# A change to a kernel

A Trainium2 kernel in raw Bass. Each change is traced through the code before it is run; then its result is given, and at the end why.

## The inputs

From the reference program:

~~~python
D_MODEL = 1024
BATCH = 1
SEQ = 256
DEPTH = 2
POOL_WINDOWS = (2, 4, 8, 16)
POOL_GROUP = 128
POOL_WIDTH = POOL_GROUP * len(POOL_WINDOWS)
ATTN_HEADS = 8
HEAD_DIM = 64
ATTN_WIDTH = ATTN_HEADS * HEAD_DIM
MOBA_BLOCK = 256
MOBA_TOPK = 3
Q_CHUNK = 64
RNN_BLOCKS = 10
RNN_BLOCK = 128
RNN_WIDTH = RNN_BLOCKS * RNN_BLOCK
RNN_CONV = 4
RG_C = 8.0
D_FF = 2816
FFN_CONV = 3
EPS = 1e-6
NEG_INF = -1e30
N_EVEN = (DEPTH + 1) // 2
N_ODD = DEPTH // 2
PLE_DIM = 256
Q_BLOCK = 128
MLA_HEADS = 8
MLA_Q_RANK = 256
MLA_KV_RANK = 128
MLA_NOPE = 64
MLA_ROPE = 32
MLA_V = 64
ROPE_THETA = 10000.0
DIFF_HEADS = 4
DIFF_QK = 64
DIFF_V = 128
WIN_HEADS = 8
WIN_KV_HEADS = 2
WIN_GROUP = WIN_HEADS // WIN_KV_HEADS
WIN_HEAD_DIM = 64
WINDOW = 128
N_ALIBI = DIFF_HEADS + WIN_HEADS
N_BRANCH = 3
BRANCH_WIDTH = 512
CONV_WIDTH = 3
IN_COLS = sum(IN_SPLITS)
_drawn_inputs = setup_inputs
def setup_inputs(seed=0):
    out = dict(first_inputs(seed))
    for name, value in second_inputs(seed + 1).items():
        if name != "x":
            out[name + "_2"] = value
    return out
def setup_inputs(seed=0):
    import zlib
    import numpy as np
    out = dict(_drawn_inputs(seed))
    spreads = {}
    factors = {'pa_q_gain': 4.505,
     'pa_k_gain': 4.939,
     'rg_b_a': 8.0,
     'rg_b_x': 8.0,
     'ffn_conv_b': 3.988,
     'g_q_lora_2': 8.0,
     'g_kv_lora_2': 8.0,
     'g_mla_q_2': 8.0,
     'g_mla_k_2': 8.0,
     'g_diff_q_2': 3.311,
     'g_diff_k_2': 3.445,
     'lam_q1_2': 9.197,
     'lam_q2_2': 8.0,
     'lam_k2_2': 5.05,
     'g_diff_out_2': 3.131,
     'g_win_q_2': 8.0,
     'g_win_k_2': 8.0,
     'conv_b_2': 5.702,
     'g_ple_2': 2.692,
     'g_ple_in_2': 7.198}
    for name, (base, spread) in spreads.items():
        noise = np.random.default_rng([zlib.crc32(name.encode()), seed]).standard_normal(out[name].shape)
        drawn = base * np.exp(spread * noise) if base else spread * noise
        out[name] = jnp.asarray(drawn.astype(out[name].dtype))
    for name, factor in factors.items():
        out[name] = (out[name] * factor).astype(out[name].dtype)
    return out
~~~

## The kernel

This version passes the check below. Parts that the changes do not touch are left out, as marked.

~~~python
from contextlib import ExitStack
import concourse.bass as bass
from concourse import mybir
ALU = mybir.AluOpType
ACT = mybir.ActivationFunctionType
AX = mybir.AxisListType
F32 = mybir.dt.float32
F32R = mybir.dt.float32r
I32 = mybir.dt.int32
P = 128
S = 256
D = 1024
DT = D // P
# ... lines 14 to 37 left out
def kind(stage):
    return stage.rstrip("01") if stage != "pa" else "pa"
def unit_bases():
    at, out = 0, {}
# ... lines 42 to 55 left out
    at, out = 0, {}
# ... lines 57 to 60 left out
def build(nc, W, XT, CON, CON0, VEC, PW, RW, PE_T, POSR, POSC, LAM, OUT, stages=STAGES):
# ... lines 62 to 65 left out
    with ExitStack() as ctx:
# ... lines 67 to 70 left out
        bank = [ctx.enter_context(nc.psum_tensor(f"bank{i}", [P, 512], F32)) for i in range(8)]
        raw = sb("raw", [P, NRAW, UW])
        w_hi = sb("w_hi", [P, NW, UW], F32R)
        esink = sb("esink", [P, 8, 2])
        w_lo = sb("w_lo", [P, NW, UW], F32R)
        x = sb("x", [P, DT, S])
        hf = sb("hf", [P, DT, S])
        sq = sb("sq", [P, DT, S])
        crs = sb("crs", [P, 3, S])
# ... lines 80 to 90 left out
        qk = sb("qk", [P, 25, S])
        val = sb("val", [P, 9 * S])
        lg = sb("lg", [P, 2, 512])
        pt = sb("pt", [P, 2, 512])
# ... lines 95 to 99 left out
        sums = sb("sums", [P, 24, 2])
        nsink = small[:, 1:9]
        rec = sb("rec", [P, 4, 2])
        dtmp = crs[:, 0].rearrange("p (a n) -> p a n", a=2)
# ... lines 104 to 107 left out
        hr = (crs[:, 0], crs[:, 1], lg[:, 1, 0:S])
# ... lines 109 to 119 left out
        def c_(name):
            a, w = con_at[name]
            return con[:, a:a + w]
# ... lines 123 to 127 left out
        names = """con_in gain_in vec_in pos_in pa_in pool_in rg_in pe_in out_done
            setup geo_trig geo_ready lam_exp rgc_act rgc_ready
            pick_in spread_in mask_in picked hi_done lo_done w_used
            x_up sq_ready sq_sum st_done rms_done rinv_done hhi_done h_ready scaled
            acc_done br_up mg_up ple_ev h2hi h2_ready
# ... lines 133 to 138 stand in the diff
            emb_ev est_sum est_done erms pehi pe_ready
            first_hi first_lo second_hi second_lo
            act_chain dve_chain pool_chain""".split()
        sems = {n: sem(n) for n in names}
# ... lines 143 to 145 left out
        def plus(c, i, k):
            return c if i is None else i * k + c
# ... lines 148 to 165 left out
        hys = [s for s in used if kind(s) == "hy"]
        atts = [s for s in used if kind(s) in ("pa", "hy")]
        ffs = [s for s in used if kind(s) in ("ffn", "hf")]
        ffs_hf = [s for s in used if kind(s) == "hf"]
        causals = [s for s in used if kind(s) == "ffn"]
        ples = [s for s in used if kind(s) == "ple"]
        def ff_base(s):
            return B[s] + (kind(s) == "hf")
        def stored(n):
            if "pa" in used and B["pa"] <= n < B["pa"] + UNITS["pa"]:
                return first + B["pa"] + PA_ORDER[n - B["pa"]]
            for a in ffs:
                u = n - ff_base(a)
                if kind(a) == "hf" and -1 <= u <= 32:
# ... lines 180 to 184 left out
            if "rg" in used and B["rg"] <= n < B["rg"] + UNITS["rg"]:
                return first + B["rg"] + RG_STORED.index(RG_ORDER[n - B["rg"]])
            for a in hys:
# ... lines 188 to 190 left out
        def scaled_before(s):
            return sum(SCALED[kind(a)] for a in used[:used.index(s)])
# ... lines 193 to 196 left out
        def parts_late(s, step):
            return kind(s) == "hf" or step == FF_STEPS - 1
        LAST = {"pa": [11], "ffn": [32], "rg": [14], "hf": [0, 33], "hy": [26, 28, 30, 34], "ple": [3]}
        gemms = [(s, j) for s in used for j in range(len(LAST[kind(s)]))]
        def ples_of(s):
            return ffs_hf.index(s)
        def acc_ready(eng, s, j, b):
            if b < 3:
                eng.wait_ge(sems["acc_done"], 3 * gemms.index((s, j)) + b + 1)
            else:
                eng.wait_ge(sems["w_used"], B[s] + LAST[kind(s)][j] + 1)
        def acc_free(eng, s, j, b):
            i = gemms.index((s, j))
            if i:
                ps, pj = gemms[i - 1]
                if kind(s) == "hf" and j:
# ... lines 213 to 215 left out
                elif kind(ps) == "hy" and pj < 3:
                    eng.wait_ge(sems["br_up"], 12 * hys.index(ps) + 4 * pj + b + 1)
                elif kind(ps) == "ple":
                    eng.wait_ge(sems["ple_ev"], 4 * ples.index(ps) + b + 1)
                else:
# ... lines 221 to 227 stand in the diff
            return slice(qt * S, (qt + 1) * S)
        def turned(s, qt, kt):
            at = P * (qt + kt) if kind(s) == "pa" else kt * S + qt * P
            return slice(at, at + P)
        def tiles_of(s, qt):
            return range(qt + 1) if kind(s) == "pa" else range(2)
        def total(s, what):
            n = 0
            for a in atts:
                if a == s:
                    break
                n += PLAN[kind(a)][what]
            return n
        def spread_bank(s, k):
# ... lines 242 to 245 left out
            return bank[2 + (total(s, "pairs") + k) % 4]
        def group_turns(s):
            return 4 if kind(s) == "pa" else 10
        def group_of(s, e):
            return bank[e % 4] if e < group_turns(s) else bank[(total(s, "groups") + e) % 2]
        def group_ready(eng, s, e):
# ... lines 252 to 254 left out
            elif e in (7, 8, 10, 11, 12):
                eng.wait_ge(sems["grp_done"], total(s, "parts") + {7: 1, 8: 2, 10: 3, 11: 4, 12: 5}[e])
            else:
                eng.wait_ge(sems["w_used"], ub + {9: 7, 13: 8, 14: 9, 15: 10, 16: 11, 17: 12}.get(e, e - 5) + 1)
        def scale_no(s, e):
            es = [0, 1, 2, 3] if kind(s) == "pa" else [0, 1, 2, 3, 4, 5, 6, 14, 15]
            return scaled_before(s) + es.index(e) + 1 if e in es else None
        def att_maps(s):
            out = []
            if kind(s) == "pa":
                for h in range(8):
                    p = 64 * (h % 2)
                    out.append(dict(q=[(h // 2, p, 64)], k=[(4 + h // 2, p, 64)], dist="causal", slope=2.0 ** -(h + 1),
                                    v=("pa", h), g=h // 4, slot=h % 4, w=64, sink=None, col=h))
                return out
            al = [2.0 ** (-8.0 * (i + 1) / 12) for i in range(12)]
            for h, m in ((0, 0), (1, 0), (0, 1), (1, 1), (2, 0), (3, 0), (2, 1), (3, 1)):
                t, p = 2 * m + h // 2, 64 * (h % 2)
                out.append(dict(q=[(t, p, 64)], k=[(4 + t, p, 64)], dist="plain", slope=al[8 + h],
                                v=("diff", h), g=h, slot=m, w=128, sink=None, col=2 * h + m))
# ... lines 275 to 286 stand in the diff
            o, w = {"pa": ((h // 4) * 512 + kt * 256 + (h % 4) * 64, 64),
                    "diff": ((h // 2) * 512 + kt * 256 + (h % 2) * 128, 128),
                    "mla": (1024 + kt * 512 + h * 64, 64), "win": (2048 + kt * 128 + h * 64, 64)}[which]
            return val[:, o:o + w]
        def ended(s, i):
            ms = att_maps(s)
# ... lines 293 to 299 stand in the diff
            return both[::-1] if kind(s) == "pa" else both
        def use_no(s, what):
            n = total(s, "maps") + total(s, "opairs")
            for i in range(PLAN[kind(s)]["maps"] + 1):
                for u in uses(s, i):
# ... lines 305 to 310 stand in the diff
            return pair(hf, p) if p < 4 else pair(qk, p - 4)
        cq = ot[:].rearrange("p a (b n) -> p (a b) n", b=2)
        block = ctx.enter_context(nc.Block())
        @block.sync
        def _(sp):
# ... lines 316 to 329 left out
            for n in range(NRAW, N_UNITS):
                sp.wait_ge(sems["lo_done"], n - NRAW + 1)
                sp.dma_start(raw[:, n % NRAW], W[stored(n)]).then_inc(raw_in[n % NRAW], 16)
                if n == NRAW:
                    for g in range(4):
                        rows = slice(32 * g, 32 * g + 32)
# ... lines 336 to 340 left out
                elif n == NRAW + 1:
# ... lines 342 to 344 left out
                elif n == NRAW + 2:
                    sp.dma_start(posr, POSR.broadcast_to([P, S])).then_inc(sems["pos_in"], 16)
                    sp.dma_start(posc, POSC).then_inc(sems["pos_in"], 16)
                    sp.dma_start(lamv, LAM.broadcast_to([P, 8 * 64])).then_inc(sems["pos_in"], 16)
# ... lines 349 to 356 left out
        def _(act):
            state = {"split": 2}
            link = Chain(act, "act_chain")
            def split(n0, i=None):
# ... lines 361 to 363 left out
                nc.scalar.activation(w_hi[:, n0 % NW], raw[:, n0 % NRAW], ACT.Copy).then_inc(sems["hi_done"], 1)
# ... lines 365 to 382 left out
            def norm(s, between=None):
# ... lines 384 to 389 left out
                else:
                    nc.scalar.activation(odr[:, 0, 0:1], eps, ACT.Copy)
                    act.wait_ge(first_in, 16)
                    nc.scalar.activation(w_hi[:, 0, 0:UW // 2], raw[:, 0, 0:UW // 2], ACT.Copy).then_inc(sems["first_hi"], 1)
# ... lines 394 to 397 left out
                    nc.scalar.activation(w_hi[:, 0, UW // 2:], raw[:, 0, UW // 2:], ACT.Copy).then_inc(sems["hi_done"], 1)
# ... lines 399 to 401 left out
                    nc.scalar.activation(w_hi[:, 1, 0:UW // 2], raw[:, 1, 0:UW // 2], ACT.Copy).then_inc(sems["second_hi"], 1)
                    act.wait_ge(raw_in[1], 16)
                    nc.scalar.activation(w_hi[:, 1, UW // 2:], raw[:, 1, UW // 2:], ACT.Copy).then_inc(sems["hi_done"], 1)
# ... lines 405 to 417 left out
            def ffn(s):
# ... lines 419 to 421 left out
                T = qk[:, 0:4, :]
# ... lines 423 to 428 left out
                def step(s0, i=None):
# ... lines 430 to 463 left out
                    nc.scalar.activation(pair(y_hi[:, y_slot(s0)], 0), pair(qk, 3), ACT.Copy).then_inc(sems["yhi"], 1)
# ... lines 465 to 490 left out
            def evacuate(s, e, dst, square=None, src=slice(0, 512)):
# ... lines 492 to 501 left out
                if square is not None:
                    last = nc.scalar.activation(square, b[:, src], ACT.Square)
                last.then_inc(sems["in_ev"], 1)
            def token_values(s, e, o, src=0, w=256):
# ... lines 506 to 508 left out
                for kt in range(2):
                    last = nc.scalar.activation(val[:, o + kt * w:o + (kt + 1) * w], b[:, src + kt * w:src + (kt + 1) * w],
                                                ACT.Copy, scale=rinv_t[:, S + kt:S + kt + 1])
                return last
            def set_slot(s, k):
                q = total(s, "pairs") + k
# ... lines 515 to 517 left out
            def set_root(s, j, dim, count):
                act.wait_ge(sems["hst_mm"], total(s, "pairs") + count)
                half = slice((j == 2) * S, (j == 2) * S + S)
                nc.scalar.activation(hr[j], bank[6][:, half], ACT.Sqrt, bias=eps, scale=1.0 / dim)\
                    .then_inc(sems["hroot"], 1)
            def turn(s, u):
                n = use_no(s, u)
                act.wait_ge(sems["pt_done"], n + 1)
                src = bank[6 + n % 2][:]
                if u[0] == "map":
                    w = 3 * P if kind(s) == "pa" else 4 * P
                    nc.scalar.activation(pt[:, u[1] % 2, 0:w], src[:, 0:w], ACT.Copy).then_inc(sems["pt_ev"], 1)
                elif kind(s) == "hy" and u[1] < 2:
                    nc.scalar.activation(ot_tiles(s, u[1]), src, ACT.Copy, scale=v_(f"g_dout{s[-1]}"))\
                        .then_inc(sems["pt_ev"], 1)
                else:
                    nc.scalar.activation(ot_tiles(s, u[1]), src, ACT.Copy).then_inc(sems["pt_ev"], 1)
            def softmax(s, i):
                m, n = att_maps(s)[i], total(s, "maps") + i
                act.wait_ge(sems["lp_done"], n + 1)
                for qt in range(2):
                    p = lg[:, i % 2, q_keys(s, qt)]
                    if m["dist"]:
                        src, sc = p, -1.0
                    else:
                        src, sc = bank[4 + i % 2][:, qt * S:(qt + 1) * S], 1.0
                    if m["sink"] is not None:
                        h = m["sink"]
                        nc.scalar.activation(esink[:, h, qt:qt + 1], v_(f"sink{s[-1]}", h), ACT.Exp,
                                             bias=nm[:, i, qt:qt + 1])
                    last = nc.scalar.activation(p, src, ACT.Exp, bias=nm[:, i, qt:qt + 1], scale=sc,
                                                accum_out=sums[:, m["col"], qt:qt + 1])
# ... lines 550 to 561 stand in the diff
                    if kind(s) == "hy" and i == n - 2:
                        branch_input(s, 0)
                        branch_input(s, 1)
# ... lines 565 to 570 stand in the diff
                                turn(s, u)
                    if i < n and not early and (i or kind(s) == "pa"):
                        softmax(s, i)
                    if kind(s) == "pa" and i == 7:
                        pooled(s, 0)
                    if kind(s) == "hy" and i == 9:
                        act.wait_ge(sems["od_ss"], hys.index(s) + 1)
                        nc.scalar.activation(odr[:], odss[:], ACT.Sqrt, bias=eps, scale=1.0 / 128)\
                            .then_inc(sems["od_root"], 1)
                    if kind(s) == "pa" and i == 5:
                        turn(s, ("pair", 0))
                        act.wait_ge(sems["pt_ev"], use_no(s, ("pair", 0)) + 1)
                        act.wait_ge(sems["w_used"], B[s] + 8)
                        to_h(s, hf, 2)
                    held = (9, n - 1) if kind(s) == "hy" else (5,)
# ... lines 586 to 589 left out
            def to_h(s, src, j):
                nc.scalar.activation(pair(h_hi, j), pair(src, j), ACT.Copy).then_inc(sems["h2hi"], 1)
            def pooled(s, j):
                act.wait_ge(sems["vec_in"], 16)
                act.wait_ge(sems["pm_done"], j + 1)
                for t in range(2):
                    last = nc.scalar.activation(hf[:, 2 * j + t], bank[4 + j][:, t * S:(t + 1) * S], ACT.Copy,
# ... lines 597 to 599 left out
                to_h(s, hf, j)
            def pa(s):
# ... lines 602 to 616 left out
                turn(s, ("pair", 1))
                act.wait_ge(sems["pt_ev"], use_no(s, ("pair", 1)) + 1)
# ... lines 619 to 626 left out
            def rg(s):
# ... lines 628 to 630 left out
                def scaled(u):
                    act.wait_ge(sems["scaled"], c0 + RG_SCALED.index(u) + 1)
# ... lines 633 to 647 left out
                for k in range(RG_STEPS):
                    hb = lambda t, c: rgh[:, 16 * k + 8 * t + c:16 * k + 8 * t + c + 1]
                    col = lambda v, t: v[:, 2 * k + t:2 * k + t + 1]
# ... lines 651 to 686 left out
            def hy(s):
# ... lines 688 to 693 left out
                for e in (2, 3, 4, 5):
                    after(ub + e)
                    if e == 3:
                        act.wait_ge(sems["cst_done"], 2 * L + 2)
                        for j, (dim, w) in enumerate(((256, 0), (128, 1))):
                            nc.scalar.activation(crs[:, j], bank[6][:, j * S:(j + 1) * S], ACT.Sqrt, bias=eps,
# ... lines 700 to 702 left out
                nc.scalar.activation(y_hi[:, 0].rearrange("p a n -> p (a n)"), ot[:, 0], ACT.Copy)
                nc.scalar.activation(y_hi[:, 1, 0], ot[:, 1, 0:S], ACT.Copy).then_inc(sems["chi"], 1)
# ... lines 705 to 725 left out
                b = bank[(total(s, "groups") + 15) % 2]
                nc.scalar.activation(qk[:, 12], b[:, 0:S], ACT.Copy)
# ... lines 728 to 733 left out
                after(ub + 12)
                attention(s, {2 * j + 1: ub + 13 + j for j in range(12)})
                act.dma_start(val[:, 0:512], PE_T[int(c)]).then_inc(sems["pe_in"], 16)
                act.wait_ge(sems["in_ev"], total(s, "groups") + 30)
# ... lines 738 to 747 stand in the diff
                for j in range(4):
                    act.wait_ge(sems["mg_up"], 4 * L + j + 1)
                    to_h(s, sq, j)
                after(ub + 30)
                act.wait_ge(sems["pe_in"], 16 * (L + 1))
                nc.scalar.activation(y_hi[:, 1].rearrange("p a n -> p (a n)"), val[:, 0:512], ACT.Copy).then_inc(sems["pehi"], 1)
                for n in range(31, 34):
                    after(ub + n)
            def ple(s):
                L, ub = ples.index(s), B[s]
                norm(s)
                after(ub + 1)
                i = used.index(s) + 1
                for b in range(4):
                    act.wait_ge(sems["scaled"], scaled_before(s) + b + 1)
                    nc.scalar.activation(pair(wide, 8 + b), bank[b][:], ACT.Sigmoid).then_inc(sems["ple_ev"], 1)
                    if i < len(used):
                        if b == 1:
                            after(ub + 2)
                        elif b == 2:
# ... lines 768 to 770 left out
            def hf_(s):
                L = ples_of(s)
                def embedding():
                    for b in range(4):
                        acc_ready(act, s, 0, b)
                        for t in range(2):
                            nc.scalar.activation(wide[:, 2 * b + t], bank[b][:, t * S:(t + 1) * S], ACT.Copy,
# ... lines 778 to 781 left out
                nc.scalar.activation(crs[:, 1], bank[3][:, 0:S], ACT.Sqrt, bias=eps, scale=1.0 / D).then_inc(sems["erms"], 1)
                ffn(s)
            act.wait_ge(sems["setup"], 1)
            for s in used:
# ... lines 786 to 791 left out
                else:
                    {"pa": pa, "rg": rg, "hy": hy, "hf": hf_, "ple": ple}[k](s)
        @block.vector
        def _(dve):
# ... lines 796 to 821 left out
            def norm(s, between=None):
# ... lines 823 to 844 left out
                V.tensor_tensor(sq[:, 0], sq[:, 0], sq[:, 1], ALU.add).then_inc(sems["sq_sum"], 1)
# ... lines 846 to 851 left out
                V.reciprocal(rinv_t[:, 0:w], rinv_t[:, 0:w]).then_inc(sems["rinv_done"], 1)
# ... lines 853 to 860 left out
            def evacuate(s, e, dst):
                group_ready(dve, s, e)
                z = group_of(s, e)[:].rearrange("p (a n) -> p a n", a=2)
                V.tensor_tensor(dst, z, rinv.unsqueeze(1).broadcast_to([P, 2, S]), ALU.mult).then_inc(sems["in_ev"], 1)
# ... lines 865 to 870 left out
            def update(s, j):
                for b in range(4):
                    acc_ready(dve, s, j, b)
                    V.tensor_tensor(pair(x, b), pair(x, b), bank[b][:], ALU.add).then_inc(sems["x_up"], 1)
                    onward(s, b)
            def embedding(s):
# ... lines 877 to 880 left out
                V.tensor_tensor(wide[:, 8], wide[:, 8], wide[:, 9], ALU.add).then_inc(sems["est_sum"], 1)
            def ffn(s):
# ... lines 883 to 885 left out
                T = qk[:, 0:4, :]
# ... lines 887 to 968 left out
            def geometry(part):
                A, K = geo[:, 2], geo[:, 3]
                if part == 0:
# ... lines 972 to 981 left out
                    V.tensor_reduce(lamt[:, 0:4], lamp, AX.X, ALU.add).then_inc(sems["lam_exp"], 1)
# ... lines 983 to 990 left out
                else:
                    V.tensor_tensor(c_("win_mask"), c_("win_mask"), pair(geo, 0), ALU.add)
            def cosines():
                dve.wait_ge(sems["geo_trig"], 2)
                link(V.tensor_tensor(half_sin, half_sin, half_sin, ALU.mult))
                V.tensor_scalar(geo[:, 2], half_sin, -2.0, 1.0, ALU.mult, ALU.add).then_inc(sems["geo_ready"], 1)
                dve.wait_ge(sems["geo_ready"], 1)
                dve.wait_ge(sems["lam_exp"], 2)
                for a in range(2):
                    link(V.tensor_tensor(lamt[:, 8 + a:9 + a], lamt[:, 4 + 2 * a:5 + 2 * a], lamt[:, 5 + 2 * a:6 + 2 * a],
                                         ALU.subtract))
                    link(V.tensor_scalar(lamt[:, 8 + a:9 + a], lamt[:, 8 + a:9 + a], LAM0[a], None, ALU.add))
            def set_scale(s, j):
                dve.wait_ge(sems["hroot"], total(s, "sets") + j + 1)
                V.reciprocal(hr[j], hr[j]).then_inc(sems["hr_ready"], 1)
            def head_norm(s, k, tiles, gains):
                q = total(s, "pairs") + k
# ... lines 1008 to 1012 left out
            def logits(s, i):
                m, n = att_maps(s)[i], total(s, "maps") + i
                dve.wait_ge(sems["s_done"], n + 1)
                src = bank[4 + i % 2]
                if m["dist"]:
                    if i >= 2:
                        dve.wait_ge(sems["pt_done"], use_no(s, ("map", i - 2)) + 1)
                    w = 3 * P if m["dist"] == "causal" else 4 * P
                    d = {"causal": pa_con[:, 0:w], "win": c_("win_mask"),
# ... lines 1022 to 1024 left out
                    if m["dist"] == "causal":
                        for qt in range(2):
                            red = V.tensor_reduce(nm[:, i, qt:qt + 1], lg[:, i % 2, q_keys(s, qt)], AX.X, ALU.min)
                    else:
                        red = V.tensor_reduce(nm[:, i], lg[:, i % 2].rearrange("p (a n) -> p a n", a=2), AX.X, ALU.min)
                    if m["sink"] is not None:
                        link(red)
                        red = V.tensor_scalar(nm[:, i], nm[:, i], nsink[:, m["sink"]:m["sink"] + 1], None, ALU.min)
                else:
                    red = V.tensor_reduce(nm[:, i], src[:].rearrange("p (a n) -> p a n", a=2), AX.X, ALU.max, negate=True)
                red.then_inc(sems["lp_done"], 1)
            def outputs(s, g):
                K, ms = kind(s), att_maps(s)
# ... lines 1038 to 1053 stand in the diff
                        last = V.tensor_tensor(dst[:, q], src[:, q], rec[:, 0:4, q].unsqueeze(2).broadcast_to([P, 4, 64]),
                                               ALU.mult)
                    last.then_inc(sems["o_ev"], 1)
                    return
                h, L = g, hys.index(s)
                link(V.tensor_scalar(rec[:, 1], rec[:, 1], lamt[:, 8 + int(s[-1]):9 + int(s[-1])], None, ALU.mult))
                for q in range(2):
                    last = V.tensor_scalar(dtmp[:, q], O[:, q * S + 128:q * S + 256], rec[:, 1, q:q + 1], None, ALU.mult)
                link(last)
                od = ot[:, h // 2].rearrange("p (q h d) -> p q h d", q=2, h=2)[:, :, h % 2]
                for q in range(2):
                    last = V.scalar_tensor_tensor(out=od[:, q], in0=O[:, q * S:q * S + 128], scalar=rec[:, 0, q:q + 1],
                                                  in1=dtmp[:, q], op0=ALU.mult, op1=ALU.subtract)
                last.then_inc(sems["od_free"], 1)
                dve.wait_ge(sems["od_free"], 4 * L + h + 1)
                for q in range(2):
                    link(V.tensor_tensor(dtmp[:, q], od[:, q], od[:, q], ALU.mult))
# ... lines 1071 to 1076 stand in the diff
                    .then_inc(sems["h2_ready"], 1)
            def attention(s, fillers):
                n = PLAN[kind(s)]["maps"]
                logits(s, 0)
                logits(s, 1)
                if kind(s) == "hy":
# ... lines 1083 to 1088 left out
                    pg = lambda t: v_("pa_gain", t)
                    head_norm(s, 2, (2, 3), (pg(2), pg(3)))
                    head_norm(s, 3, (6, 7), (pg(6), pg(7)))
                    after(B[s] + 4)
# ... lines 1093 to 1098 stand in the diff
                        evacuate(s, *fillers[i][1:])
                    if kind(s) == "pa" and i == 5:
                        low_heads(s, 0, 2)
                    if i + 2 < n:
                        logits(s, i + 2)
                    if kind(s) == "hy" and i == 11:
                        L = hys.index(s)
                        dve.wait_ge(sems["od_root"], L + 1)
                        link(V.reciprocal(odr[:], odr[:]))
                        link(V.tensor_scalar(odr[:], odr[:], 1.0 - LAM0[int(s[-1])], None, ALU.mult))
                        for p in range(2):
                            for q in range(2):
                                o = ot[:, p].rearrange("p (q h d) -> p q h d", q=2, h=2)[:, q]
                                last = V.tensor_tensor(o, o, odr[:, 2 * p:2 * p + 2, q].unsqueeze(2)
                                                       .broadcast_to([P, 2, 128]), ALU.mult)
# ... lines 1114 to 1124 stand in the diff
                for e in range(2):
                    scale_group(s, e)
                    after(ub + e)
                dve.wait_ge(sems["vec_in"], 16)
# ... lines 1129 to 1149 left out
            def rg_constants():
                dve.wait_ge(sems["rgc_act"], 2)
                e, ln, u, msk, t = rgt[:, 1], rgt[:, 2], rgt[:, 3], rgt[:, 4], rgt[:, 5]
                link(V.tensor_scalar(u, e, 1.0, -1.0, ALU.add, ALU.add))
                link(V.tensor_scalar(msk, u, 0.0, None, ALU.is_equal))
                link(V.tensor_tensor(u, u, msk, ALU.add))
                link(V.tensor_tensor(ln, ln, msk, ALU.add))
                link(V.reciprocal(u, u))
# ... lines 1158 to 1160 left out
                link(V.tensor_tensor(t, t, ln, ALU.add))
# ... lines 1162 to 1164 left out
            def rg(s):
                norm(s)
                at = lambda u: B[s] + RG_ORDER.index(u)
                def gate(k):
                    dve.wait_ge(sems["w_used"], at(f"g{k}") + 1)
                    g = qk[:, 2:4] if k % 2 == 0 else qk[:, 22:24]
                    V.tensor_tensor(g, bank[4][:].rearrange("p (a n) -> p a n", a=2),
                                    rinv.unsqueeze(1).broadcast_to([P, 2, S]), ALU.mult).then_inc(sems["scaled"], 1)
# ... lines 1173 to 1186 left out
                def gates(k):
# ... lines 1188 to 1194 left out
                    V.scalar_tensor_tensor(out=pair(qk, 6), in0=pair(qk, 6), scalar=1.0, in1=pair(qk, 4),
                                           op0=ALU.add, op1=ALU.mult).then_inc(sems["rm"], 1)
# ... lines 1197 to 1260 left out
            def low_merged(s, j):
                dve.wait_ge(sems["h2hi"], 4 * atts.index(s) + j + 1)
                V.tensor_tensor(pair(h_lo, j), pair(sq, j), pair(h_hi, j).bitcast(F32), ALU.subtract)\
                    .then_inc(sems["h2_ready"], 1)
            def hy(s):
# ... lines 1266 to 1294 left out
                rotate(crs[:, 2:3], 1, bank[7], 2 * L).then_inc(sems["kro_done"], 1)
# ... lines 1296 to 1307 left out
                dve.wait_ge(sems["bc_done"], total(s, "pairs") + 10)
# ... lines 1309 to 1341 left out
            def ple(s):
# ... lines 1343 to 1346 left out
                for b in range(4):
# ... lines 1348 to 1355 left out
                    V.tensor_tensor(pair(x, b), pair(x, b), pair(wide, 8 + b), ALU.add).then_inc(sems["x_up"], 1)
# ... lines 1357 to 1367 left out
        def _(pool):
# ... lines 1369 to 1386 left out
            def pooling(s):
                pool.wait_ge(sems["pa_in"], 32)
                for half in range(2):
                    pool.wait_ge(sems["in_ev"], total(s, "groups") + 6 + half)
# ... lines 1391 to 1434 left out
        def _(pe):
            T = nc.tensor
# ... lines 1437 to 1530 left out
            def ffn(s):
                f, ub, causal = ffs.index(s), ff_base(s), kind(s) == "ffn"
                def step(s0, i=None):
# ... lines 1534 to 1537 left out
                    if s0:
                        unit(a, i)
                        if s0 >= 2:
                            if causal:
                                pe.wait_ge(sems["cvu"], plus(FF_STEPS * causals.index(s) + s0 - 1, i, 2))
# ... lines 1543 to 1578 left out
            def embedding_sum(s):
                pe.wait_ge(sems["est_sum"], ples_of(s) + 1)
                T.matmul(bank[3][:, 0:S], ones, wide[:, 8], start=True, stop=True).then_inc(sems["est_done"], 1)
# ... lines 1582 to 1598 left out
            def set_stat(s, half, k, pairs, group, before=None):
                if group is not None:
                    pe.wait_ge(sems["in_ev"], total(s, "groups") + group + 1)
# ... lines 1602 to 1609 left out
                m.then_inc(sems["hst_mm"], len(pairs))
# ... lines 1611 to 1615 left out
            def broadcast(s, j, k, pairs):
                q = total(s, "pairs") + k
                pe.wait_ge(sems["hr_ready"], total(s, "sets") + j + 1)
                if kind(s) == "hy" and k >= 10:
                    pe.wait_ge(sems["qk_done"], q)
                    pe.wait_ge(sems["rope_done"], hys.index(s) + 1)
                elif q + len(pairs) > 4:
                    pe.wait_ge(sems["qk_done"], q + len(pairs) - 4)
# ... lines 1624 to 1633 left out
            def broadcast_ropes(s, j, k, half):
                q = total(s, "pairs") + k
                pe.wait_ge(sems["hr_ready"], total(s, "sets") + j + 1)
# ... lines 1637 to 1642 left out
            def scores(s, i):
                ms = att_maps(s)
                for j in (i - 2, i - 1):
                    if j >= 0:
                        pe.wait_ge(sems["lp_done" if ms[j]["dist"] else "exp_done"], total(s, "maps") + j + 1)
                if kind(s) == "pa" and i == 4:
                    pe.wait_ge(sems["qk_done"], total(s, "pairs") + 4)
                n = len(ms[i]["q"])
                for qt in range(2):
                    for a in range(n):
                        for m, b in ((ms[i], bank[4]), (ms[i + 1], bank[5])):
                            (tq, p, w), (tk, _, _) = m["q"][a], m["k"][a]
                            keys = q_keys(s, qt)
                            last = T.matmul(b[:, keys], qk[p:p + w, tq, qt * P:(qt + 1) * P],
                                            qk[p:p + w, tk, 0:keys.stop - keys.start], start=a == 0, stop=a == n - 1)
                            if qt and a == n - 1:
                                last.then_inc(sems["s_done"], 1)
            def transposed(s, u):
                n = use_no(s, u)
                if n >= 2:
                    pe.wait_ge(sems["pt_ev"], n - 1)
                b = bank[6 + n % 2]
                if u[0] == "map":
                    pe.wait_ge(sems["exp_done"], total(s, "maps") + u[1] + 1)
                    src = lg[:, u[1] % 2]
                else:
                    pe.wait_ge(sems["o_ev"], total(s, "opairs") + u[1] + 1)
                    src = ot[:, u[1] % 2]
                for qt in range(2):
                    for kt in range(2):
                        if u[0] == "map":
                            if kt not in tiles_of(s, qt):
                                continue
                            to, at = turned(s, qt, kt), q_keys(s, qt).start + kt * P
                        else:
                            to, at = slice(kt * S + qt * P, kt * S + qt * P + P), qt * S + kt * P
                        m = T.transpose(b[:, to], src[:, at:at + P], c_("ident"))
                m.then_inc(sems["pt_done"], 1)
            def outputs(s, i):
                m = att_maps(s)[i]
                g = total(s, "ogroups") + m["g"]
                if kind(s) == "pa" and i == 0:
                    pe.wait_ge(sems["qk_done"], total(s, "pairs") + 4)
                if kind(s) == "pa" and i == 4:
                    pe.wait_ge(sems["in_ev"], total(s, "groups") + 8)
# ... lines 1688 to 1697 stand in the diff
                    o = b[:, qt * S + m["slot"] * m["w"]:qt * S + (m["slot"] + 1) * m["w"]]
                    for kt in tiles_of(s, qt):
                        last = T.matmul(o, pt[:, i % 2, turned(s, qt, kt)], value(m["v"], kt),
# ... lines 1701 to 1714 stand in the diff
                        transposed(s, u)
            def half_units(s, n0, e0, count):
                def fill(i):
                    if i >= 2 * count:
# ... lines 1719 to 1727 left out
            def pa(s):
                ub = B[s]
                p0, g0 = total(s, "pairs"), total(s, "groups")
# ... lines 1731 to 1742 left out
                set_stat(s, 0, 2, [two(2), two(6)], 3, ("hroot", total(s, "sets") + 1))
# ... lines 1744 to 1754 left out
                a = atts.index(s)
# ... lines 1756 to 1758 left out
                transposed(s, ("map", 0))
# ... lines 1760 to 1771 left out
                def pooled(j):
                    pe.wait_ge(sems["lp_done"], total(s, "maps") + 7 + j)
# ... lines 1774 to 1787 left out
                pe.wait_ge(sems["o_ev"], total(s, "opairs") + 1)
# ... lines 1789 to 1793 left out
                def pair_one():
                    pe.wait_ge(sems["o_ev"], total(s, "opairs") + 2)
# ... lines 1796 to 1803 left out
            def rg(s):
# ... lines 1805 to 1811 left out
                def gate(k):
# ... lines 1813 to 1815 left out
                    pe.wait_ge(sems["scaled"], c0 + RG_SCALED.index(f"g{k - 1}") + 1)
# ... lines 1817 to 1860 left out
            def hy(s):
# ... lines 1862 to 1869 left out
                def latent_sums():
# ... lines 1871 to 1874 left out
                    T.matmul(bank[6][:, S:2 * S], ones, sq[:, 6], start=True, stop=True).then_inc(sems["cst_done"], 1)
# ... lines 1876 to 1879 left out
                T.matmul(bank[7][:, 0:S], c_("perm"), crs[:, 2], start=True, stop=True).then_inc(sems["rope_mm"], 1)
# ... lines 1881 to 1891 left out
                def latent_values(kt):
# ... lines 1893 to 1895 left out
                    m.then_inc(sems["grp_done" if kt == 0 else "w_used"], 1)
# ... lines 1897 to 1907 left out
                set_stat(s, 0, 7, [[((c_("rope"), t, False), t) for t in range(2)]], 9)
# ... lines 1909 to 1911 left out
                set_stat(s, 0, 10, [[((c_("krope"), g, False), 0) for g in (2, 3)]], None, ("krsq", L + 1))
# ... lines 1913 to 1923 left out
                for t in range(2):
                    m = T.matmul(bank[7][:, t * S:(t + 1) * S], c_("perm"), qk[:, 17 + t], start=True, stop=True)
# ... lines 1926 to 1938 left out
                for b in range(3):
                    for j in range(2):
                        p = 2 * b + j
                        pe.wait_ge(sems["b_ready"], 6 * L + p + 1)
# ... lines 1943 to 1952 stand in the diff
                    pe.wait_ge(sems["h2_ready"], 4 * atts.index(s) + j + 1)
                    onto(s, 3, ub + 31 + j, h_parts(j), j == 0, j == 3)
            def ple(s):
# ... lines 1956 to 1960 left out
                onto_last_two(s, 0, ub + 2, [h_parts(2), h_parts(3)], used.index(s) + 1 < len(used))
            for s in used:
                k = kind(s)
                if k in ("ffn", "hf"):
                    ffn(s)
                else:
                    {"pa": pa, "rg": rg, "hy": hy, "ple": ple}[k](s)
def const_table():
    import numpy as np
    at, width = columns(CONSTS)
# ... lines 1971 to 1976 left out
    put("ident", np.eye(P))
# ... lines 1978 to 2133 left out
~~~

## The check

Each version is built for the chip and then run in the instruction-level simulator with its race detector on. The run must end, and the outputs must be finite and agree with the reference within bounds. A version can fail by a data race, a semaphore race, a deadlock, NaN or inf, wrong values, a read of memory that it has not written, or a refusal by the build. The simulator fills memory that was never written with NaN and refuses most reads of bytes that still belong to an earlier tile. The race detector takes semaphore waits and drains, with what follows from them, as order. Queue order serves between TensorE's matmuls and transposes, except in the row-tile case below; on another engine it does not order a compute instruction's write after an earlier compute instruction's read, whatever the distance. It also counts as data races, when nothing orders them, two engines on one PSUM bank and 32-partition quadrant, reads included; two matmuls from different row tiles of one tiling mode into one bank and quadrant; and two Pool instructions in which different Q7 cores both read or both write the same 16 partitions, the cores being counted from each operand's start partition. A wait on an engine's compute instruction covers its earlier compute instructions. Most reads of SBUF or PSUM bytes last written under another tensor's name are refused, padding included.

## Change 1, to the kernel above

~~~diff
--- before.py
+++ after.py
@@ -133,6 +133,7 @@
             grp_done in_ev hst_mm krsq hroot hr_ready bc_done qk_done
             cst_done crms cf_done chi c_ready rope_mm rope_done kro_done
             s_done lp_done exp_done pt_done pt_ev pv_done o_ev od_free od_ss od_root
+            row_rec row_mm row_ev row_out
             pool_p pm_done psc sig_done bhi b_ready
             tu tg cvu cvg gelu ymul yhi ffy
             rgelu rexp rgin rtx xcv rmm rsig rth rm rsb rgy ryhi ry_ready
@@ -221,7 +222,7 @@
                     eng.wait_ge(sems["x_up"], 4 * NORM[ps] + b + 1)
         PLAN = {
             "pa": dict(groups=8, parts=0, pairs=4, sets=2, maps=8, ogroups=2, opairs=2),
-            "hy": dict(groups=30, parts=5, pairs=13, sets=3, maps=24, ogroups=8, opairs=6)}
+            "hy": dict(groups=30, parts=5, pairs=13, sets=3, maps=24, ogroups=12, opairs=2)}
         def q_keys(s, qt):
             if kind(s) == "pa":
                 return slice(qt * P, qt * P + (qt + 1) * P)
@@ -275,12 +276,12 @@
             for h in (0, 4, 1, 5, 2, 6, 3, 7):
                 p = 64 * (h // 4)
                 out.append(dict(q=[(8 + h % 4, p, 64)], k=[(12, p, 64)], dist="win", slope=al[h],
-                                v=("win", h // 4), g=4 + h // 4, slot=h % 4, w=64, sink=h, col=8 + h))
+                                v=("win", h // 4), g=4 + h % 4, slot=h // 4, w=64, sink=h, col=8 + h))
             for h in range(8):
                 p, r = 64 * (h % 2), 32 * (h % 4)
                 out.append(dict(q=[(13 + h // 2, p, 64), (17 + h // 4, r, 32)],
                                 k=[(19 + h // 2, p, 64), (23 + h // 4, r, 32)], dist=None, slope=None,
-                                v=("mla", h), g=6 + h // 4, slot=h % 4, w=64, sink=None, col=16 + h))
+                                v=("mla", h), g=8 + h // 2, slot=h % 2, w=64, sink=None, col=16 + h))
             return out
         def value(v, kt):
             which, h = v
@@ -293,7 +294,7 @@
             if i < 0 or i >= len(ms):
                 return None
             return ms[i]["g"] if all(m["g"] != ms[i]["g"] for m in ms[i + 1:]) else None
-        TURNS = {"pa": {5: [0], 8: [1]}, "hy": {12: [0], 13: [1], 16: [2], 17: [3], 21: [4], 24: [5]}}
+        TURNS = {"pa": {5: [0], 8: [1]}, "hy": {12: [0], 13: [1]}}
         def uses(s, i):
             n = PLAN[kind(s)]["maps"]
             both = ([("map", i)] if i < n else []) + [("pair", p) for p in TURNS[kind(s)].get(i, [])]
@@ -305,6 +306,17 @@
                     if u == what:
                         return n
                     n += 1
+        def row_no(s, k):
+            return 8 * hys.index(s) + k + 1
+        def row_bank(s, k):
+            return bank[2 + (total(s, "ogroups") + 4 + k) % 2]
+        def row_cols(k):
+            a = (8 + k) if k < 4 else (16 + 2 * (k - 4))
+            return slice(a, a + 5, 4) if k < 4 else slice(a, a + 2)
+        row_inv = (crs[:, 1], crs[:, 2])
+        row_wide = crs[:, 0]
+        row_pair = lambda k: rec[:, 2 * (k % 2):2 * (k % 2) + 2]
+        rows_of = {2: 4, 3: 4, 4: 6, 5: 8}
         def ot_tiles(s, p):
             if kind(s) == "pa":
                 return pair(hf, 2 + p)
@@ -550,12 +562,19 @@
                 last.then_inc(sems["exp_done"], 1)
             def branch_input(s, p):
                 ub = B[s]
-                act.wait_ge(sems["pt_ev"], use_no(s, ("pair", p)) + 1)
-                if p >= 2:
+                if p < 2:
+                    act.wait_ge(sems["pt_ev"], use_no(s, ("pair", p)) + 1)
+                else:
+                    act.wait_ge(sems["row_out"], 8 * hys.index(s) + rows_of[p])
                     act.wait_ge(sems["w_used"], ub + 25 + p - 1)
                     after(ub + 25 + p - 2)
                 nc.scalar.activation(y_hi[:, p % 2].rearrange("p a n -> p (a n)"), ot_tiles(s, p), ACT.Copy)\
                     .then_inc(sems["bhi"], 1)
+            def row_copy(s, k):
+                act.wait_ge(sems["pv_done"], total(s, "ogroups") + 4 + k + 1)
+                if k >= 2:
+                    act.wait_ge(sems["row_out"], row_no(s, k - 2))
+                nc.scalar.activation(row_inv[k % 2], row_bank(s, k)[:, S:2 * S], ACT.Copy).then_inc(sems["row_ev"], 1)
             def attention(s, fillers):
                 n = PLAN[kind(s)]["maps"]
                 for i in range(n + 1):
@@ -565,6 +584,8 @@
                     early = i % 2 == 1 and i < n and not att_maps(s)[i]["dist"] or kind(s) == "pa" and i == 7
                     if early:
                         softmax(s, i)
+                    if kind(s) == "hy" and i % 2 and i >= 11:
+                        row_copy(s, (i - 11) // 2)
                     if i:
                         for u in uses(s, i - 1):
                             if kind(s) == "hy" or u[0] == "map":
@@ -738,10 +759,10 @@
                 for b in range(3):
                     g = wide[:, 8 * b:8 * b + 8].rearrange("p a n -> p (a n)")
                     nc.scalar.activation(g, g, ACT.Sigmoid).then_inc(sems["sig_done"], 1)
+                    if b == 0:
+                        row_copy(s, 7)
                     if b < 2:
                         branch_input(s, b + 2)
-                    if b == 0:
-                        turn(s, ("pair", 5))
                 branch_input(s, 4)
                 branch_input(s, 5)
                 after(ub + 29)
@@ -1038,16 +1059,11 @@
                 mine = sorted((m for m in ms if m["g"] == g), key=lambda m: m["col"])
                 a, n, gg = mine[0]["col"], len(mine), total(s, "ogroups") + g
                 dve.wait_ge(sems["pv_done"], gg + 1)
-                if mine[0]["sink"] is not None:
-                    h = mine[0]["sink"]
-                    link(V.tensor_tensor(sums[:, a:a + n], sums[:, a:a + n], esink[:, h:h + n], ALU.add))
                 link(V.reciprocal(rec[:, 0:n], sums[:, a:a + n]))
                 O = bank[2 + gg % 2]
                 pairs = total(s, "opairs")
-                if K == "pa" or g >= 4:
-                    p = g if K == "pa" else g - 2
-                    if p >= 2:
-                        dve.wait_ge(sems["pt_done"], use_no(s, ("pair", p - 2)) + 1)
+                if K == "pa":
+                    p = g
                     src = O[:].rearrange("p (q h d) -> p q h d", q=2, h=4)
                     dst = ot[:, p % 2].rearrange("p (q h d) -> p q h d", q=2, h=4)
                     for q in range(2):
@@ -1071,6 +1087,29 @@
                 last = V.tensor_reduce(odss[:, h], dtmp, AX.X, ALU.add)
                 if h == 3:
                     last.then_inc(sems["od_ss"], 1)
+            def row_recs(s, k):
+                a, r = row_cols(k), row_pair(k)
+                dve.wait_ge(sems["exp_done"], total(s, "maps") + 8 + 2 * k + 2)
+                if k < 4:
+                    link(V.tensor_tensor(sums[:, a], sums[:, a], esink[:, k:k + 5:4], ALU.add))
+                link(V.reciprocal(r, sums[:, a]))
+                if k:
+                    dve.wait_ge(sems["row_mm"], row_no(s, k - 1))
+                for qt in range(2):
+                    last = V.tensor_copy(row_wide[:, qt * P:(qt + 1) * P].rearrange("p (c n) -> p c n", c=2),
+                                         r[:, :, qt].unsqueeze(2).broadcast_to([P, 2, 64]))
+                last.then_inc(sems["row_rec"], 1)
+            def row_outputs(s, k):
+                b, z = row_bank(s, k), row_inv[k % 2]
+                dve.wait_ge(sems["row_ev"], row_no(s, k))
+                if k >= 4:
+                    V.tensor_tensor(qk[:, k - 4], b[:, 0:S], z, ALU.mult).then_inc(sems["row_out"], 1)
+                    return
+                to = slice(64 * (k % 2), 64 * (k % 2) + 64)
+                for c in range(2):
+                    at = slice(64 * c, 64 * c + 64)
+                    last = V.tensor_tensor(hf[to, 4 + 2 * c + k // 2], b[at, 0:S], z[at], ALU.mult)
+                last.then_inc(sems["row_out"], 1)
             def low_heads(s, n, j):
                 dve.wait_ge(sems["h2hi"], 4 * atts.index(s) + n + 1)
                 V.tensor_tensor(pair(h_lo, j), pair(hf, j), pair(h_hi, j).bitcast(F32), ALU.subtract)\
@@ -1093,6 +1132,8 @@
                 for i in range(1, n, 2):
                     if i + 1 < n:
                         logits(s, i + 1)
+                    if kind(s) == "hy" and i >= 11:
+                        row_outputs(s, (i - 11) // 2)
                     if i in fillers and fillers[i][2] is None:
                         values(s, fillers[i][1], 512)
                     elif i in fillers:
@@ -1114,11 +1155,16 @@
                             last.then_inc(sems["o_ev"], 1)
                     if kind(s) == "pa" and i == 7:
                         low_heads(s, 1, 0)
-                    for e in (i - 1, i):
-                        if ended(s, e) is not None:
-                            outputs(s, ended(s, e))
+                    if kind(s) == "hy" and i >= 9:
+                        row_recs(s, (i - 9) // 2)
+                    else:
+                        for e in (i - 1, i):
+                            if ended(s, e) is not None:
+                                outputs(s, ended(s, e))
                     if i in fillers:
                         after(fillers[i][0])
+                if kind(s) == "hy":
+                    row_outputs(s, 7)
             def pa(s):
                 ub = B[s]
                 norm(s)
@@ -1688,10 +1734,7 @@
                 if kind(s) == "hy" and i == 0:
                     pe.wait_ge(sems["in_ev"], total(s, "groups") + 18)
                 if m["slot"] == 0 and m["g"] >= 2:
-                    if kind(s) == "hy" and m["g"] - 2 < 4:
-                        pe.wait_ge(sems["od_free"], 4 * hys.index(s) + m["g"] - 1)
-                    else:
-                        pe.wait_ge(sems["o_ev"], total(s, "opairs") + m["g"] - 2 - 2 + 1)
+                    pe.wait_ge(sems["od_free"], 4 * hys.index(s) + m["g"] - 1)
                 pe.wait_ge(sems["pt_ev"], use_no(s, ("map", i)) + 1)
                 b = bank[2 + g % 2]
                 for qt in range(2):
@@ -1701,14 +1744,35 @@
                                         start=kt == 0, stop=kt == tiles_of(s, qt)[-1])
                 if ended(s, i) is not None:
                     last.then_inc(sems["pv_done"], 1)
+            def row_weights(s, k):
+                if k < 2:
+                    pe.wait_ge(sems["od_free"], 4 * hys.index(s) + 3 + k)
+                else:
+                    pe.wait_ge(sems["row_out"], row_no(s, k - 2))
+                pe.wait_ge(sems["row_rec"], row_no(s, k))
+                b = row_bank(s, k)
+                for qt in range(2):
+                    m = T.transpose(b[:, S + qt * P:S + (qt + 1) * P], row_wide[:, qt * P:(qt + 1) * P], c_("ident"))
+                m.then_inc(sems["row_mm"], 1)
+            def row_pairs(s, k):
+                ms, i, b = att_maps(s), 8 + 2 * k, row_bank(s, k)
+                row_weights(s, k)
+                pe.wait_ge(sems["pt_ev"], use_no(s, ("map", i + 1)) + 1)
+                for kt in range(2):
+                    for c in range(2):
+                        last = T.matmul(b[64 * c:64 * c + 64, 0:S], value(ms[i + c]["v"], kt), pt[:, c, kt * S:(kt + 1) * S],
+                                        start=kt == 0, stop=kt == 1, skip_group_check=True)
+                last.then_inc(sems["pv_done"], 1)
             def attention(s, fill):
                 n = PLAN[kind(s)]["maps"]
                 for i in range(n):
                     if i % 2 and i + 1 < n:
                         scores(s, i + 1)
                     fill(i)
-                    if i:
+                    if 1 <= i <= 8:
                         outputs(s, i - 1)
+                    elif i >= 10 and i % 2 == 0:
+                        row_pairs(s, (i - 10) // 2)
                     if i == 0:
                         pe.wait_ge(sems["qk_done"], total(s, "pairs") + 13)
                     for u in uses(s, i):
@@ -1943,10 +2007,9 @@
                         if p == 0:
                             pe.wait_ge(sems["in_ev"], g0 + 30)
                             onto(s, b, ub + 25, y_parts(0), True, False, between={
-                                2: lambda: outputs(s, 23),
-                                4: lambda: pe.wait_ge(sems["o_ev"], total(s, "opairs") + 5),
-                                6: lambda: pe.wait_ge(sems["o_ev"], total(s, "opairs") + 6)})
-                            transposed(s, ("pair", 5))
+                                2: lambda: row_pairs(s, 7),
+                                4: lambda: pe.wait_ge(sems["row_out"], row_no(s, 6)),
+                                6: lambda: pe.wait_ge(sems["row_out"], row_no(s, 7))})
                         else:
                             onto(s, b, ub + 25 + p, y_parts(p % 2), j == 0, j == 1)
                 for j in range(4):
~~~

### Trace

1. Hunks in order.
 - Semaphores `row_rec row_mm row_ev row_out` are added.
 - `PLAN["hy"]` becomes ogroups=12, opairs=2.
 - Window and MLA maps get new `g`/`slot`; `TURNS` keeps pairs 0 and 1.
 - Helpers: banks 2/3, `row_wide`=crs0, `row_inv`=crs1/crs2, halves of `rec`.
 - ACT: `branch_input` waits `row_out`; `row_copy` joins the loop and the sigmoid block; the pair 5 turn goes.
 - DVE: sink and pair code leave `outputs`; `row_recs` and `row_outputs` enter and write hf 4..7 and qk 0..3.
 - PE: `row_weights`/`row_pairs` replace `outputs` from map 8 on; the `onto` waits change.

2. Counts. `pv_done` gets 4 diff groups plus 8 row pairs = 12 = ogroups. `o_ev` gets 2 from the i==11 block = opairs. Turn uses are 24+2=26, the step `use_no` applies between layers. The window and MLA `g` values are no longer used by `outputs`, since DVE takes `row_recs` for i>=9 and PE calls `outputs` only for maps 0..7. Ended groups 0,1,2,3 fall at maps 2,3,6,7, served at DVE i=3 and 7.

3. Does each product have the right shape? `turned` puts hy keys kt at `kt*S + qt*P`, so `pt[:, c, kt*S:(kt+1)*S]` is [128 keys, 256 queries]. With `value` [128,64] stationary, the output is [64, 256] at partitions 64c. Map 8+2k+c is even or odd as c, so slot c is right. The transpose of `row_wide` [queries, (c,n)] gives [(c,n), queries] in columns S..2S, matching the product rows.

4. Head mapping. k=0 holds heads 0 and 4: sums columns `slice(8,13,4)` = 8,12; esink `0:5:4` = 0,4. k=3 gives 11,15 and 3,7, within esink's 8. Head k goes to hf tile 4+k//2, half k%2; head k+4 to tile 6+k//2. The old pairs 2 and 3 held heads 0-3 in tiles 4,5 and 4-7 in 6,7: equal. MLA k=4 reads sums 16,17 and fills qk 0 with heads 0,1; k=7 fills qk 3. `rows_of` asks 4,4,6,8, the last k of each pair.

5. Written bits. Order is kt0c0 start, kt0c1 start, kt1c0, kt1c1. Would c1's start clear c0's bits? The Trainium skill's PSUM page says the clear covers the bank times the quadrants written; c0 owns quadrants 0-1, c1 owns 2-3. The weight transposes precede both, and losing their bits loses no data. All contract over 128 partitions, so no two row tiles share the bank.

6. Bank reuse. k=0 is bank 2 (totals are even), last used by diff g=2; `od_free` 4L+3 is g=2's increment, and k=1 takes 4L+4 for bank 3. For k>=2, `row_out` of k-2 is awaited. ACT reads columns S.. after `pv_done`; DVE reads 0..S only after `row_ev`. So ACT and DVE never overlap in a bank, and PE's rewrite follows both.

7. pt reuse. Turn of map 10 overwrites slot 0 after `pt_done`, and `transposed(map 10)` is issued at PE i=10 after `row_pairs(0)`. By the given rule a wait covers earlier instructions, so both slots are safe. Likewise at 12 and 22. For k=7 no later map turn exists in the layer.

8. `row_wide` is `dtmp`. The tensor_reduce of h=3 reads it at DVE i=7, and `row_recs(0)` writes it at i=9. Does `exp_done` 10 order that? No: logits 9 preceded the reduce. But `link(V.tensor_tensor(sums...))` and `link(V.reciprocal(...))` stand before the copy, and a chain wait on DVE covers the earlier reduce. Later rewrites follow `row_mm` of k-1.

9. rec halves. k and k+2 share a half; the copies of k read it without a chain. At k+1 DVE waits `row_mm` k, which follows PE's wait on `row_rec` k. The reciprocal of k+2 is after that. The k=0 half was last read by the diff code, whose `od_free` DVE waits on itself.

10. `row_inv`: `row_copy(k)` waits `row_out` of k-2. First use of crs1/crs2 at ACT i=11 follows `pv_done` from PE, itself after `qk_done` +13, so the printed head-norm and rope uses are over. The hf 4..7 writes come earlier than before (DVE i=11). Its DVE readers are covered by the chain waits, and ACT readers by `row_ev`. Other hf users inside the left-out hy lines cannot be seen.

11. Deadlock, first trip. DVE i=9: logits 10 needs PE scores at i=9 and `pt_done` of map 8; logits 11 needs map 9's transpose at PE i=9; `exp_done` 10 is ACT i=9. Then `row_rec` 0. PE i=10 has `row_rec` 0 and `pt_ev` of map 9 (ACT i=10), emits `pv_done`. ACT i=11 `row_copy(0)`, DVE i=11 `row_outputs(0)` after logits 12, whose needs are the map 10 transpose at PE i=10 and scores at PE i=11. No cycle.

12. Middle trip. ACT i=17 runs early `softmax(17)` before `row_copy(3)`; PE i=17 scores 18 needs exp 16 and 17. DVE i=17 logits 18 follows those, then `row_ev` 3, whose `pv_done` was PE i=16, needing `row_rec` 3 from DVE i=15 (exp 14 and 15). It holds.

13. Last trip. DVE i=23: `row_outputs(6)` from PE i=22, filler, `row_recs(7)` with `row_mm` 6. It then waits `row_ev` 7. ACT: `in_ev` +30, sigmoid 0, `row_copy(7)`, needing PE's `row_pairs(7)` at between-point 2. PE first waits `b_ready` for p=0. Is that produced by DVE after attention? Its producer is left out; however the old DVE loop also blocked on `pv_done` of `outputs(s, 23)` at this same PE point, so DVE being blocked behind PE's `b_ready` wait is not new. `row_copy(7)` precedes `branch_input(2)`, which needs unit 25 done; that unit needs `row_out` 7 and 8. Ordered correctly. Points 4 and 6 free banks 2 and 3, used by k=6 and k=7.

14. Operand rules. `row_outputs` takes one PSUM and one SBUF input, both starting at 64c, and writes fp32 SBUF at 0 or 64. That is at most one PSUM tensor input, and there are not two SBUF inputs in different quadrants. ACT reads PSUM in fp32. Column-tile output at partition 64 starts on a 32-multiple. Readers of hf and qk in `branch_input` see DVE's bytes after `row_out`.

15. Weighing. No fault is found. The riskiest new access is the `row_wide` write over `dtmp`, closed by `link(V.reciprocal(r, sums[:, a]))`; next is the interleaved pair of starts in one bank, closed by the quadrant rule. Residual doubt lies in left-out hy lines and the builder's acceptance of the column-tile matmul. The forecast is a pass.

Verdict before the run: it passes the check (chance of passing: 80 in 100).

### Result

The version passed the check. It also gave the right result on a Trainium2 chip.

## Why change 1 passed

A near version deadlocked:

~~~text
DeadlockException: Deadlock detected!
simulate(): machine quiescent with 11 timeline(s) still parked — deadlock:
  Core 0: PE waits for DVE, DVE waits for ACT, ACT waits for PE.
  The program has branches, so an instruction said to be still to come may never run.
  Core 0: PE is stuck at I-11252 (EventSemaphore, just before kernel.py:1485): row_out (Sem166) is 7 and must be >= 8. DVE I-4367 (TensorTensor, kernel.py:1106) would add 1, but DVE is stuck at it; 8 more instructions would add to it.
[cut]
~~~

From that version to this one:

~~~diff
--- before.py
+++ after.py
@@ -760,8 +760,8 @@
                     g = wide[:, 8 * b:8 * b + 8].rearrange("p a n -> p (a n)")
                     nc.scalar.activation(g, g, ACT.Sigmoid).then_inc(sems["sig_done"], 1)
+                    if b == 0:
+                        row_copy(s, 7)
                     if b < 2:
                         branch_input(s, b + 2)
-                    if b == 0:
-                        row_copy(s, 7)
                 branch_input(s, 4)
                 branch_input(s, 5)
~~~

The riskiest point is the last pair. In `row_outputs(s, 7)` the vector engine waits for `row_ev`, which only the scalar engine's `row_copy(s, 7)` gives. In this version that copy stands before `branch_input(s, b + 2)` for `b == 0`.

That call, with p=2, waits for `w_used` at `ub + 25 + p - 1` = ub+26, so for unit ub+25 to finish. TensorE runs that unit in `onto(..., between=...)`. Inside it are `row_pairs(s, 7)`, then waits for `row_out` from k=6 and from k=7, `row_no(s, 7)` being 8 in the first hy layer. The copy waits only for the `pv_done` of `row_pairs(s, 7)`, at point 2, and for `row_out` of k=5, which the vector engine gives earlier in its loop, so it can run while the unit is unfinished.

The near version puts `row_copy(s, 7)` after `branch_input(s, 2)`. Its message fits: PE holds at `row_out` 7, needing 8; DVE is stuck at the TensorTensor that would add it, and waits for ACT; ACT waits for PE. The message does not name ACT's instruction; it is likely the `w_used` wait. The rule comes from the code: an engine that waits for a unit must first issue what that unit waits for.

The two column halves in one bank hold by the PSUM page: `first_mm` clears only the quadrants written, here 0-1 or 2-3.

The trace in hindsight. The forecast was right. Step 13 decided it: it placed `row_copy(7)` ahead of `branch_input(2)` and named unit 25's need of `row_out` 7 and 8, the cycle the near version falls into. Recounted and found to hold: 12 `pv_done`, 26 turn uses, banks 2 and 3 for k=6 and 7, and the trips at i=9 to 11, 17 and 23. 

Steps 8 and 10 rest on the chain, whose code is left out. Step 10 also rests on left-out hy lines for the other users of hf and crs. Step 13 rests on them for `b_ready`. The result settles these for the simulator, along with the builder's acceptance of the column-tile matmuls; the chip run gave the right result separately.

To carry over. When a last step moves to another engine inside a unit that TensorE interleaves with waits, list what the unit waits for, and check that each engine issues its part before it waits for that unit's completion.
